# A change to a kernel

A Trainium2 kernel in raw Bass. Each change is traced through the code before it is run; then its result is given, and at the end why.

## The inputs

From the reference program:

~~~python
D_MODEL = 1024
BATCH = 1
SEQ = 512
DEPTH = 1
D_MIX = D_MODEL
ATT_WIDTH = D_MIX // 2
POOL_WIDTH = D_MIX - ATT_WIDTH
HEAD_DIM = 64
N_HEADS = ATT_WIDTH // HEAD_DIM
IDX_HEADS = 4
IDX_DIM = 64
IDX_ROPE_DIM = 32
INDEX_TOPK = 256
POOL_WINDOWS = (2, 4, 8, 16)
N_POOL_GROUPS = len(POOL_WINDOWS)
POOL_CH = POOL_WIDTH // N_POOL_GROUPS
D_FF = 2816
ROPE_THETA = 10000.0
NORM_EPS = 1e-6
Q_BLOCK = 128
IN_SPLITS = (ATT_WIDTH, ATT_WIDTH, ATT_WIDTH, IDX_HEADS * IDX_DIM, IDX_DIM, IDX_HEADS, POOL_WIDTH)
IN_COLS = sum(IN_SPLITS)
GRID_W = 64
CTX_LEN = 256
A_HEADS = 8
A_KV_HEADS = 2
A_GROUPS = A_HEADS // A_KV_HEADS
B_HEADS = 8
B_KV_HEADS = 2
B_GROUPS = B_HEADS // B_KV_HEADS
WINDOW = 128
BLOCK = 128
CONV_WIDTH = 3
LN_EPS = 1e-5
QK_EPS = 1e-6
N_MOD = 6
DEEPNORM_ALPHA = (2.0 * DEPTH) ** 0.25
DEEPNORM_BETA = (8.0 * DEPTH) ** -0.25
OFF_QA = 0
OFF_KA = OFF_QA + A_HEADS * HEAD_DIM
OFF_VA = OFF_KA + A_KV_HEADS * HEAD_DIM
OFF_QB = OFF_VA + A_KV_HEADS * HEAD_DIM
def setup_inputs(seed=0):
    out = dict(first_inputs(seed))
    for name, value in second_inputs(seed + 1).items():
        if name != "x":
            out[name + "_2"] = value
    return out
def setup_inputs(seed=0):
    import zlib
    import numpy as np
    out = dict(_drawn_inputs(seed))
    spreads = {}
    factors = {'ffn1_norm': 4.541,
     'mix_norm': 3.858,
     'q_norm': 8.0,
     'k_norm': 8.0,
     'ffn2_norm': 7.579,
     'ctx_2': 8.0,
     'c_ctx_2': 4.854,
     'b_mod_2': 6.121,
     'b_in_2': 8.0,
     'attn_sink_2': 8.0,
     'q_norm_g_2': 8.0,
     'k_norm_g_2': 8.0,
     'w_branch_a_2': 2.715,
     'w_branch_b_2': 3.194,
     'ln1_b_2': 2.873,
     'conv_b_2': 8.0,
     'ln2_b_2': 2.851}
    for name, (base, spread) in spreads.items():
        noise = np.random.default_rng([zlib.crc32(name.encode()), seed]).standard_normal(out[name].shape)
        drawn = base * np.exp(spread * noise) if base else spread * noise
        out[name] = jnp.asarray(drawn.astype(out[name].dtype))
    for name, factor in factors.items():
        out[name] = (out[name] * factor).astype(out[name].dtype)
    return out
~~~

## The kernel

This version passes the check below. Parts that the changes do not touch are left out, as marked.

~~~python
from contextlib import ExitStack
import numpy as np
import concourse.bass as bass
from concourse import mybir
F32 = mybir.dt.float32
F32R = mybir.dt.float32r
I32 = mybir.dt.int32
ALU = mybir.AluOpType
ACT = mybir.ActivationFunctionType
AX_X = mybir.AxisListType.X
P = 128
D = 1024
S = 512
KT = D // P
ST = S // P
FF = 2816
NF = FF // P
CTX = 256
CT = CTX // P
HS = S // 2
DH = 64
NH = 8
ATT = NH * DH
NKV = 2
# ... lines 25 to 30 left out
RMS_EPS, QK_EPS, LN_EPS = 1e-6, 1e-6, 1e-5
IDX_SCALE = (IDX_HEADS ** -0.5) * (IDX_DIM ** -0.5)
ALPHA = 2.0 ** 0.25
# ... lines 34 to 39 left out
SLOTS = 4
SLAB = 8 * P
# ... lines 42 to 49 left out
VEC = {"ffn1_norm": (0, 0, 8), "mix_norm": (0, 8, 8), "ffn2_norm": (0, 16, 8), "b_mod": (0, 24, 48),
# ... lines 51 to 62 left out
    before = np.where(col >= row, np.float32(0), neg)
    after = np.where(col <= row, np.float32(0), neg)
# ... lines 65 to 70 left out
        for where, half in parts:
# ... lines 72 to 84 left out
        self.engine, self.sem, self.n, self.links = engine, sem, 0, 0
    def link(self, instruction):
        instruction.then_inc(self.sem, 1)
        self.n, self.links = self.n + 1, self.links + 1
        self.engine.wait_ge(self.sem, self.n)
# ... lines 90 to 111 left out
def _build(nc, t, stack):
    stages = []
    def stage(name, slabs, width, sources):
        base = sum(s["slabs"] for s in stages)
# ... lines 116 to 122 left out
        for n, (f0, nf) in enumerate(PARTS_OF[name]):
# ... lines 124 to 152 left out
    stage_of = {s["name"]: s for s in stages}
    nxt = {a["name"]: b for a, b in zip(stages, stages[1:])}
    by_act = {"idx", "pool", "q", "k", "v", "gates"}
    drain_base, totals = {}, {"v": KT, "a": 0}
# ... lines 157 to 166 left out
    def at(name, where, cols, dt=F32):
        room, first = where
        base, size = first_byte[room]
        assert (first + cols) * 4 <= size, (name, room)
        return nc.alloc_sbuf_tensor_at(name, [P, cols], dt, offset=base + first * 4)
# ... lines 172 to 177 left out
    actH = at("actH", ("act", 0), KT * S, F32R)
    actL = at("actL", ("act", KT * S), KT * S, F32R)
    hidH = at("hidH", ("hid", 0), KT * S, F32R)
    hidL = at("hidL", ("hid", KT * S), KT * S, F32R)
    raw = sb("raw", SLOTS * SLAB)
    wH = sb("wH", SLOTS * SLAB, F32R)
    wL = sb("wL", SLOTS * SLAB, F32R)
    const = sb("const", N_CONST)
    cols = sb("cols", 4 * P)
    ones = sb("ones", P)
# ... lines 188 to 190 left out
    rB = at("rB", ("stats", 0), S)
    acc = at("acc", ("stats", S), S)
    sq = at("sq", ("stats", 2 * S), S)
    rn = sb("rn", ST)
    small = sb("small", 4 * 64)
    modc = sb("modc", 48)
# ... lines 197 to 215 left out
    ln_col = sb("ln_col", 2 * KT)
    ln_mean = sb("ln_mean", 4 * ST)
    ln_out = sb("ln_out", 2 * KT)
# ... lines 219 to 221 left out
    ident = cv("ident")
    def col(name, n):
        g, first, _ = VEC[name]
# ... lines 225 to 263 left out
    attnB = at("attnB", ("free", ST * ATT), ST * ATT)
    mA = at("mA", ("free", 2 * ST * ATT), S)
    mB = at("mB", ("free", 2 * ST * ATT + S), S)
    cg = at("cg", ("free", 0), 2 * S)
    cu = at("cu", ("free", 2 * S), 2 * S)
    h3 = at("h3", ("free", 6 * S), S)
    sq2 = at("sq2", ("free", 4 * S), 2 * S)
    dev = at("dev", ("free", 10 * S), 2 * S)
# ... lines 272 to 277 stand in the diff
    x_in = [sem(f"x_in{n}") for n in range(2 * ST)]
    vec_in, const_in, misc_in, ctx_in, bias_in = sem("vec_in"), sem("const_in"), sem("misc_in"), sem("ctx_in"), sem("bias_in")
    tables_in = sem("tables_in")
    raw_in = [sem(f"raw_in{j}") for j in range(SLOTS)]
# ... lines 282 to 284 left out
    lo_ready = sem("lo_ready")
    slab_done = sem("slab_done")
    drained_v, drained_a = sem("drained_v"), sem("drained_a")
# ... lines 288 to 291 left out
    act_hi = sem("act_hi")
    act_ready = sem("act_ready")
    hid_ready = sem("hid_ready")
    sq_ready = sem("sq_ready")
    acc_done = sem("acc_done")
    row_sum, rn_ready, row_bcast = sem("row_sum"), sem("rn_ready"), sem("row_bcast")
# ... lines 298 to 311 left out
    logit, probs, prob_T, probT_a, probT_v, pv, attn_out = (sem(n) for n in (
        "logit", "probs", "prob_T", "probT_a", "probT_v", "pv", "attn_out"))
    sink_sum, sink_exp = sem("sink_sum"), sem("sink_exp")
# ... lines 315 to 322 stand in the diff
    half_done, half_drained = sem("half_done"), sem("half_drained")
    fin_v, gb_in, stored = sem("fin_v"), sem("gb_in"), sem("stored")
    def units1():
# ... lines 326 to 358 left out
    lower, upper = slice(0, DH), slice(DH, P)
# ... lines 360 to 364 left out
    TURN_BANK = [4, 5, 6, 7, 4, 5] + [n % 8 for n in range(K_TURNS, len(TURNS2))]
    ACC_TOTAL = [KT, 2 * KT, 3 * KT, 5 * KT, 6 * KT]
# ... lines 367 to 377 stand in the diff
    V_TURNS = [sum(nb > 1 for nb in blocks_of[:n]) for n in range(len(blocks_of) + 1)]
    GROUPS1, GROUPS2 = len(group1) // NH, len(group2) // NH
# ... lines 380 to 386 left out
    def tile(buf, n, w=S):
        return buf[:, bass.ds(n * w, w)]
    def bank(b, w=512, first=0):
        return ps[:, b, first:first + w]
    def turned(n):
        what, branch, h, q = TURNS2[n]
        own, other = (lower, upper) if branch == 0 else (upper, lower)
        src = ps[own, TURN_BANK[n], :].rearrange("p (m s) -> p m s", m=2 if what == "c" else 4)
        if what == "q":
            into = (qA, qB)[branch][:].rearrange("p (m s) -> p m s", m=NH)[:, 4 * h:4 * h + 4, q * P:(q + 1) * P]
            return src, into[own], into[other], None
        high, low = ((b[:].rearrange("p (v s) -> p v s", v=NKV)) for b in ((kHA, kHB)[branch], (kLA, kLB)[branch]))
        if what == "c":
# ... lines 400 to 405 stand in the diff
    def rotate(E, link, v, tmp, heads, groups, half, cos, sin, last=None):
        w = groups * 2 * half
# ... lines 408 to 422 left out
        else:
            ins.then_inc(last, 1)
# ... lines 425 to 427 left out
        link = chain.link
# ... lines 429 to 435 left out
    def _(sp):
        for half in range(2):
# ... lines 438 to 440 left out
        def slab(st, i, j, first=False):
# ... lines 442 to 447 left out
        def slabs(st, first, end):
            def body(i):
                for j in range(SLOTS):
                    slab(st, i, j)
            loop(sp, first, end, body)
        for st in stages:
# ... lines 454 to 483 left out
    def _(pool):
# ... lines 485 to 490 left out
        def lows(st, i, then=None):
# ... lines 492 to 500 left out
        link = chain.link
# ... lines 502 to 522 left out
        for st in stages:
# ... lines 524 to 538 left out
    def _(pe):
        def product(out, a, b, first, last):
            return nc.tensor.matmul(out, a, b, start=first, stop=last)
        def split_product(out, wh, wl, xh, xl, first, last):
            product(out, wh, xh, first, False)
            product(out, wh, xl, False, False)
            return product(out, wl, xh, False, last)
# ... lines 546 to 555 left out
        def feature_tiles(name, opH, opL, ready, K=KT, drained=drained_v, after=None, late=None, peel=0, during=None, tail=None,
                          first=None):
            st = stage_of[name]
            def body(i):
                for j in range(SLOTS):
                    pe.wait_ge(lo_ready, (i * 4 + (st["base"] + j + 1)) * 2)
                    pe.wait_ge(drained, i * 4 + (drain_base[name] + j - 3))
                    for k in range(K):
                        if j == 0:
                            pe.wait_ge(ready[0], ready[1] + k + 1)
                        a = j * SLAB + k * P
                        mm = split_product(bank(j), wH[:, a:a + P], wL[:, a:a + P],
                                           opH[:, k * S:(k + 1) * S], opL[:, k * S:(k + 1) * S], k == 0, k == K - 1)
                        if during and (i, j, k) == (1, 0, 3):
                            during()
                    mm.then_inc(slab_done, 1)
                    if after and isinstance(i, int):
                        after(i, j)
                    if tail and isinstance(i, int):
                        tail(j)
                    if late and j == 1 and not (isinstance(i, int) and i == 0):
                        late(i - 1)
            for i in range(peel):
                if i == 0 and first:
                    first()
                else:
                    body(i)
            loop(pe, peel, st["its"] - (1 if tail else 0), body)
            if tail:
                body(st["its"] - 1)
        def token_tiles(name, width, bank0, before, after=None):
            st = stage_of[name]
            before()
            for j in range(SLOTS):
                pe.wait_ge(lo_ready, (st["base"] + j + 1) * 2)
                for kk in range(2):
                    k, a = 2 * j + kk, j * SLAB + kk * width
                    for q in range(ST):
                        xh, xl = (b[:, k * S + q * P:k * S + (q + 1) * P] for b in (actH, actL))
# ... lines 595 to 608 left out
        for k in range(KT):
            if k >= 4:
                pe.wait_ge(act_ready, k - 3)
# ... lines 612 to 616 left out
            if k == 0:
                pe.wait_ge(gain_in, 16)
                nc.tensor.transpose(bank(7, KT), vec_rows[0:KT, 0:P], ident[0:KT, 0:KT]).then_inc(gain_T, 1)
        def first_slabs():
            for j, k0, k1, then in ((0, 0, 4, None), (1, 0, 4, vector_turns), (0, 4, 8, None), (1, 4, 8, None),
                                    (2, 0, 8, lambda: spread_rows(0)), (3, 0, 8, None)):
                if k0 == 0:
                    pe.wait_ge(lo_ready, (j + 1) * 2)
                for k in range(k0, k1):
                    if j == 0:
                        pe.wait_ge(act_ready, k + 1)
                    a = j * SLAB + k * P
                    mm = split_product(bank(j), wH[:, a:a + P], wL[:, a:a + P],
                                       actH[:, k * S:(k + 1) * S], actL[:, k * S:(k + 1) * S], k == 0, k == KT - 1)
                if k1 == KT:
                    mm.then_inc(slab_done, 1)
                if then:
                    then()
        def natural(n, tiles, ready):
            half, q = n // ST, n % ST
            for k in range(4):
# ... lines 638 to 646 stand in the diff
                for k in range(K):
                    if j == 0:
                        pe.wait_ge(ready[0], ready[1] + k + 1)
# ... lines 650 to 655 stand in the diff
                    if half == 0:
# ... lines 657 to 678 stand in the diff
                sums = mod_hook(name, n) if (name, n) in MOD_FIRST else None
                if name == "f1" and n == 2:
# ... lines 681 to 689 stand in the diff
                              during=during if n == 2 else None, peel=1 if sums or during and n == 2 else 0)
        def norm_hook(n):
            def after(i, j):
# ... lines 693 to 723 left out
        st = stage_of["ctxkv"]
        for j in range(SLOTS):
            pe.wait_ge(lo_ready, (st["base"] + j + 1) * 2)
            for kk in range(4):
# ... lines 728 to 730 left out
                for q in range(CT):
# ... lines 732 to 734 left out
                    xh, xl = (c[k // 4][:, at_k + q * P:at_k + (q + 1) * P] for c in (hcH, hcL))
# ... lines 736 to 765 left out
        st = stage_of["pool"]
# ... lines 767 to 861 left out
        def turn2(n):
            what, branch, h, q = TURNS2[n]
            before = [m for m in range(n) if TURN_BANK[m] == TURN_BANK[n]]
# ... lines 865 to 888 left out
        pe.wait_ge(drained_v, drain_base["proj2"])
        feature_tiles("gates", actH, actL, (act_ready, 3 * KT), drained=drained_a, tail=key_turns)
# ... lines 891 to 901 left out
        def merge(i):
            for j in range(SLOTS):
                pe.wait_ge(lo_ready, (i * 4 + (stage_of["merge"]["base"] + j + 1)) * 2)
                pe.wait_ge(drained_v, i * 4 + (drain_base["merge"] + j - 3))
                for k in range(KT):
                    if j == 0:
                        pe.wait_ge(act_ready, 4 * KT + KT)
                    a = j * SLAB + k * P
                    mm = split_product(bank(j + 4 * (k // 4)), wH[:, a:a + P], wL[:, a:a + P],
# ... lines 911 to 938 stand in the diff
        chain = Chain(act, a_step)
        link = chain.link
        act.dma_start(ident, t["const"][:, 0:P]).then_inc(const_in, 16)
        act.wait_ge(cleared, 1)
        act.dma_start(vec_rows[0:KT, 0:P], vec_sources[0][1].rearrange("(r c) -> r c", c=P)).then_inc(gain_in, 16)
        def load_mod(chunk, first=False):
# ... lines 945 to 950 left out
        def split(st, i, j):
            if st is None:
                return
            a, w = j * SLAB, st["width"]
            act.wait_ge(raw_in[j], i * (16 * st["dmas"]) + 16 * (st["raw"] + st["dmas"]))
            if st["name"] != "f1_up0" or not isinstance(i, int):
                act.wait_ge(slab_done, i * 4 + (st["base"] + j - 3))
            for b in (a, a + w // 2):
                nc.scalar.activation(wH[:, b:b + w // 2], raw[:, b:b + w // 2], ACT.Copy).then_inc(hi_ready, 1)
        def slabs(name, per, drain, finish=None):
            st = stage_of[name]
            def body(i, then, k):
                for j in range(SLOTS):
                    drain(i, j)
                    split(then, k, j)
                if finish:
                    finish(i)
            chain.loop(0, st["its"] - 1, per, lambda i: body(i, st, i + 1))
            links = chain.links
            body(st["its"] - 1, nxt.get(name), 0)
            assert chain.links - links == per
# ... lines 972 to 1026 left out
        def token_stage(name, bank0, into, width, wait=None):
# ... lines 1028 to 1072 left out
        for n in range(2 * ST):
            into, q = (qT1, kT1)[n // ST], n % ST
# ... lines 1075 to 1109 left out
        def modulated(i, j):
            m = i * 4 + j
            act.wait_ge(drained_v, i * 4 + (drain_base["f2_down2"] + j + 1))
            nc.scalar.activation(tile(actH, m), tile(x, m), ACT.Identity, scale=modc[:, bass.ds(m + 8, 1)],
                                 bias=modc[:, bass.ds(m, 1)]).then_inc(act_hi, 1)
# ... lines 1115 to 1119 left out
        def gate(i, j):
            act.wait_ge(slab_done, i * 4 + (stage_of["gates"]["base"] + j + 1))
            nc.scalar.activation(tile(gates, i * 4 + j), bank(j), ACT.Sigmoid,
                                 bias=col("b_gate", i * 4 + j)).then_inc(drained_a, 1)
        def turned_high(n):
            act.wait_ge(q2_T, max(n, 1) + 1)
            src, high, _, copy = turned(n)
# ... lines 1127 to 1134 left out
        slabs("gates", 0, gate_and_keys)
        for n in range(4, len(TURNS2)):
            turned_high(n)
        attention(group2, len(group1), prob2, probT2)
        for k in range(KT):
# ... lines 1140 to 1162 stand in the diff
                buf = (cg, cu)[j % 2][:, (j // 2) * S:(j // 2 + 1) * S]
                act.wait_ge(slab_done, i * 4 + (stage_of[name]["base"] + j + 1))
                act.wait_ge(hid_ready, i * 2 + (2 * (NF + KT) + PARTS3[n0][0] + j // 2 - 1))
                nc.scalar.activation(buf, bank(j), ACT.Identity, scale=col("conv_w1", chan),
                                     bias=col("conv_b", chan)).then_inc(conv_c, 1)
                if j % 2:
                    gbuf = cg[:, (j // 2) * S:(j // 2 + 1) * S]
                    act.wait_ge(drained_v, i * 4 + (drain_base[name] + j))
# ... lines 1171 to 1175 left out
        for q in range(ST):
            act.wait_ge(fin_T, q + 1)
            nc.scalar.activation(out_block(q), bank(4 + q), ACT.Copy, accum_out=ssq[:, q:q + 1]).then_inc(fin_sum, 1)
# ... lines 1179 to 1188 left out
    def _(dve):
        chain = Chain(dve, v_step)
        link = chain.link
        V = nc.vector
        def rsqrt(out, v, w, last=None):
            a = small[:, 64:64 + w]
            link(V.tensor_scalar(out.bitcast(I32), v.bitcast(I32), 1, None, ALU.logical_shift_right))
            link(V.tensor_scalar(out.bitcast(I32), out.bitcast(I32), -1.0, RSQRT_MAGIC, ALU.mult, ALU.add))
            for step in range(3):
                link(V.tensor_tensor(a, out, out, ALU.mult))
                link(V.scalar_tensor_tensor(a, a, -0.5, v, ALU.mult, ALU.mult))
                ins = V.scalar_tensor_tensor(out, a, 1.5, out, ALU.add, ALU.mult)
                if step == 2 and last is not None:
                    ins.then_inc(last[0], 1)
                    dve.wait_ge(*last)
                else:
                    link(ins)
# ... lines 1206 to 1214 left out
        def add_term(term, count):
            V.tensor_tensor(acc[:], acc[:], term, ALU.add).then_inc(acc_done, 1)
            dve.wait_ge(acc_done, count)
# ... lines 1218 to 1278 left out
        def last_down(name, scale, gain, act0, hi0, sq0, acc0):
            st, d0 = stage_of[name], drain_base[name]
            link(V.memset(acc[:], 0.0))
            def body(i):
                for j in range(SLOTS):
                    m = i * 4 + j
                    dve.wait_ge(slab_done, i * 4 + (st["base"] + j + 1))
                    V.scalar_tensor_tensor(tile(x, m), bank(j), scale, tile(x, m), ALU.mult, ALU.add).then_inc(drained_v, 1)
                    dve.wait_ge(drained_v, i * 4 + (d0 + j + 1))
                    dve.wait_ge(act_hi, i * 4 + (hi0 + j + 1))
                    V.scalar_tensor_tensor(tile(actL, m), tile(x, m), col(gain, m), tile(actH, m).bitcast(F32),
                                           ALU.mult, ALU.subtract).then_inc(act_ready, 1)
                    dve.wait_ge(sq_ready, i * 4 + (sq0 + j + 1))
                    add_term(sq[:], i * 4 + (acc0 + j + 1))
            chain.loop(0, 2, 0, body)
            dve.wait_ge(act_ready, act0 + KT)
# ... lines 1295 to 1318 left out
        for n, (f0, nf) in enumerate(PARTS):
# ... lines 1320 to 1395 left out
        def pick(q, first=0, end=TOPK // 8):
# ... lines 1397 to 1404 left out
        def head_scales(n, out, last=None):
# ... lines 1406 to 1417 left out
        def attention(units, n0, prob, probT):
            def logits(n):
# ... lines 1420 to 1426 left out
                V.tensor_tensor_reduce(out=prob[:, (n % 3) * 768:][:, 0:u["W"]], in0=src, in1=u["mask"],
                                       scale=-(DH ** -0.5), scalar=start, op0=ALU.add, op1=ALU.min,
# ... lines 1429 to 1471 left out
        for n, (f0, nf) in enumerate(PARTS):
# ... lines 1473 to 1487 left out
        st, d0 = stage_of["f2_down2"], drain_base["f2_down2"]
        def modulated(i):
            for j in range(SLOTS):
                m = i * 4 + j
                dve.wait_ge(slab_done, i * 4 + (st["base"] + j + 1))
                V.scalar_tensor_tensor(tile(x, m), bank(j), 0.5, tile(x, m), ALU.mult, ALU.add).then_inc(drained_v, 1)
                dve.wait_ge(drained_v, i * 4 + (d0 + j + 1))
                link(V.tensor_scalar(h[:], tile(x, m), modc[:, bass.ds(m + 8, 1)], modc[:, bass.ds(m, 1)],
                                     ALU.mult, ALU.add))
                dve.wait_ge(act_hi, i * 4 + (3 * KT + j + 1))
# ... lines 1498 to 1503 stand in the diff
            dve.wait_ge(slab_done, stage_of[f"proj{g}"]["base"] + SLOTS)
            for q in range(ST):
                V.tensor_tensor(nat[:, q * 1536 + g * 512:][:, 0:512], bank((4, 0, 4)[g] + q),
                                bias2[:, g * 512:(g + 1) * 512], ALU.add).then_inc(drained_v, 1)
        dve.wait_ge(drained_v, drain_base["merge"])
        HB = NH + NKV
        for q in range(ST):
            a = q * 1536
            xa = nat[:, a:a + HB * DH].rearrange("p (h d) -> p h d", d=DH)
# ... lines 1513 to 1521 left out
        for q in range(ST):
# ... lines 1523 to 1526 left out
            for n, first, heads in ((0, 0, NH), (1, NH, NKV)):
                last = q2_rot if q == ST - 1 and n == 1 else None
                rotate(V, link, xb[:, first:first + heads, :], tC[:, 0:heads * DH].rearrange("p (h d) -> p h d", d=DH),
                     heads, 2, DH // 4, gained(n, 0, q), gained(n, 1, q), last=last)
        for n in range(len(TURNS2)):
            src, high, low, copy = turned(n)
# ... lines 1533 to 1535 left out
            V.tensor_tensor(low, src, high.bitcast(F32), ALU.subtract).then_inc(q2_lo, 1)
        dve.wait_ge(q2_lo, len(TURNS2))
        attention(group2, len(group1), prob2, probT2)
        for k in range(KT):
            dve.wait_ge(at_hi, 4 + k + 1)
            V.tensor_tensor(tile(actL, k), bank(k), tile(actH, k).bitcast(F32), ALU.subtract).then_inc(act_ready, 1)
        def merge(i):
            for j in range(SLOTS):
                m = i * 4 + j
                dve.wait_ge(slab_done, i * 4 + (stage_of["merge"]["base"] + j + 1))
                link(V.tensor_tensor(mA[:], bank(j), tile(gates, m), ALU.mult))
                V.tensor_tensor(mB[:], bank(4 + j), tile(gates, m + 8), ALU.mult).then_inc(drained_v, 1)
                dve.wait_ge(drained_v, i * 4 + (drain_base["merge"] + j + 1))
                link(V.tensor_tensor(mA[:], mA[:], mB[:], ALU.add))
                link(V.tensor_scalar(tile(hidH, m), mA[:], 1.0, None, ALU.mult))
                V.tensor_tensor(tile(hidL, m), mA[:], tile(hidH, m).bitcast(F32), ALU.subtract).then_inc(hid_ready, 1)
                dve.wait_ge(hid_ready, i * 4 + (2 * NF + KT + j + 1))
        chain.loop(0, 2, 12, merge)
        def gated_tile(name, i, j, gate0):
            m = i * 4 + j
# ... lines 1556 to 1604 stand in the diff
        link(V.tensor_scalar(ln_out[:, KT:], b0, ALPHA, None, ALU.mult))
# ... lines 1606 to 1624 stand in the diff
            before = 2 * f0
            for j in range(SLOTS):
                chan = i * 2 + (f0 + j // 2 + (NF if j % 2 else 0))
                buf = (cg, cu)[j % 2][:, (j // 2) * S:(j // 2 + 1) * S]
                dve.wait_ge(conv_c, i * 4 + (before + j + 1))
                link(V.scalar_tensor_tensor(buf[:, 1:S], bank(j, S - 1), col("conv_w0", chan), buf[:, 1:S],
# ... lines 1631 to 1633 left out
                if j % 2:
                    q = j // 2
                    dve.wait_ge(drained_v, i * 4 + (d + j + 1))
                    dve.wait_ge(silu_ready, i * 2 + (2 * NF + f0 + q + 1))
                    link(V.tensor_tensor(h3[:], cg[:, q * S:(q + 1) * S], buf, ALU.mult))
                    link(V.tensor_scalar(tile(hidH, i * 2 + q), h3[:], 1.0, None, ALU.mult))
                    V.tensor_tensor(tile(hidL, i * 2 + q), h3[:], tile(hidH, i * 2 + q).bitcast(F32),
                                    ALU.subtract).then_inc(hid_ready, 1)
# ... lines 1642 to 1657 stand in the diff
        def final_mean(q0):
            for q in (q0, q0 + 1):
                dve.wait_ge(fin_T, ST + q + 1)
                V.tensor_tensor_reduce(out=out_block(ST + q), in0=bank(4 + q),
                                       in1=zero[:, 0:1].broadcast_to([P, S]), scale=1.0, scalar=0.0,
                                       op0=ALU.add, op1=ALU.add, accum_out=rest[:, q:q + 1]).then_inc(fin_copy, 1)
            dve.wait_ge(fin_copy, q0 + 2)
            two = slice(q0, q0 + 2)
# ... lines 1666 to 1671 left out
        def final_rn(q0):
            two = slice(q0, q0 + 2)
            link(V.tensor_tensor(m2[:, two], md[:, two], md[:, two], ALU.mult))
            dve.wait_ge(fin_sq, ST + q0 + 2)
            link(V.scalar_tensor_tensor(var[:, two], squares[0][:, two], LN_EPS, squares[1][:, two], ALU.add, ALU.add))
            link(V.tensor_tensor(var[:, two], var[:, two], m2[:, two], ALU.subtract))
            rsqrt(rn[:, two], var[:, two], 2)
        def last_block(q, half):
            o = out_block(half * ST + q)
# ... lines 1681 to 1702 stand in the diff
        final_rn(2)
        for q in range(1, ST):
            for half in range(2):
# ... lines 1706 to 1726 left out
~~~

## The check

Each version is built for the chip and then run in the instruction-level simulator with its race detector on. The run must end, and the outputs must be finite and agree with the reference within bounds. A version can fail by a data race, a semaphore race, a deadlock, NaN or inf, wrong values, a read of memory that it has not written, or a refusal by the build. The simulator fills memory that was never written with NaN and refuses most reads of bytes that still belong to an earlier tile. The race detector takes semaphore waits and drains, with what follows from them, as order. Queue order serves between TensorE's matmuls and transposes, except in the row-tile case below; on another engine it does not order a compute instruction's write after an earlier compute instruction's read, whatever the distance. It also counts as data races, when nothing orders them, two engines on one PSUM bank and 32-partition quadrant, reads included; two matmuls from different row tiles of one tiling mode into one bank and quadrant; and two Pool instructions in which different Q7 cores both read or both write the same 16 partitions, the cores being counted from each operand's start partition. A wait on an engine's compute instruction covers its earlier compute instructions. Most reads of SBUF or PSUM bytes last written under another tensor's name are refused, padding included.

## Change 1, to the kernel above

~~~diff
--- before.py
+++ after.py
@@ -272,6 +272,7 @@
     ln2_gB = at("ln2_gB", ("kv", 0), D)
     ln2_bB = at("ln2_bB", ("kv", D), D)
     out_nat = at("out_nat", ("free", 8 * S), ST * D)
+    aff = at("aff", ("free", 8 * S), 2 * HS)
     ps = stack.enter_context(nc.psum_tensor("ps", [P, 8, 512], F32))
     def sem(name):
         return stack.enter_context(nc.semaphore(name))
@@ -315,8 +316,8 @@
     low_zero = sem("low_zero")
     at_T, at_hi, at_lo = sem("at_T"), sem("at_hi"), sem("at_lo")
     gate_ready = sem("gate_ready")
-    sq_summed = sem("sq_summed")
     mean_sum, centred, scaled, shifted = sem("mean_sum"), sem("centred"), sem("scaled"), sem("shifted")
+    normed_x, sq_added = sem("normed_x"), sem("sq_added")
     conv_c, conv_act = sem("conv_c"), sem("conv_act")
     fin_T, fin_sum, fin_mean, fin_sq, fin_copy = (sem(n) for n in (
         "fin_T", "fin_sum", "fin_mean", "fin_sq", "fin_copy"))
@@ -367,11 +368,7 @@
     MOD_FIRST = {("f1", 1): 0, ("f1", 2): 4, ("f2", 0): 7, ("f2", 1): 11}
     ACT_BEFORE = {"f1": 0, "f2": 2 * KT, "f3": 5 * KT}
     SILU_BEFORE = {f"f{a}_up{n}": NF * (a - 1) + f0 for a in (1, 2) for n, (f0, _) in enumerate(PARTS)}
-    LN_STEPS = (("x", 0), ("x", 1), ("x", 2), ("x", 3), ("c", 0), ("d", 0), ("d", 1), ("s", 0),
-                ("x", 4), ("d", 2), ("s", 1), ("d", 3), ("s", 2), ("x", 5), ("d", 4), ("s", 3), ("d", 5), ("s", 4),
-                ("x", 6), ("d", 6), ("s", 5), ("u", 7), ("d", 7), ("s", 6), ("a", 7), ("s", 7))
-    SQUARES_IN_SLAB = ((0, 1), (2, 3), (4, 5), (6,))
-    SUMMED = {k: sum(what in "xas" for what, _ in LN_STEPS[:n + 1]) for n, (s_, k) in enumerate(LN_STEPS) if s_ == "s"}
+    SQUARED = [(k, 0, S) for k in range(4)] + [(k, half * HS, HS) for half in range(2) for k in range(4, KT)]
     MISC_DMAS = 7
     blocks_of = [u["W"] // P for u in group1 + group2]
     BY_ACT = [max(1, nb // 2) for nb in blocks_of]
@@ -400,6 +397,10 @@
             return src, high[own, :, 0:CTX], low[own, :, 0:CTX], high[other, :, 0:CTX]
         src = ps[own, TURN_BANK[n], :]
         return src, high[own, h, CTX:], low[own, h, CTX:], high[other, h, CTX:]
+    def part(buf, e):
+        return buf[:, (e % 2) * S + SQUARED[e][1]:][:, 0:SQUARED[e][2]]
+    def half_of(buf, k, half):
+        return buf[:, k * S + half * HS:][:, 0:HS]
     def out_block(n):
         return out_nat[:, (n % ST) * D + (n // ST) * 512:][:, 0:512]
     block = stack.enter_context(nc.Block())
@@ -638,9 +639,8 @@
                 pe.wait_ge(*ready(k))
                 mm = nc.tensor.transpose(bank(4 + q, P, k * P), x[:, (4 * half + k) * S + q * P:][:, 0:P], ident)
             mm.then_inc(fin_T, 1)
-        def halves_down(ready, K):
-            st = stage_of["f3_down2"]
-            d0 = drain_base["f3_down2"]
+        def token_halves(name, ready, K, seen, early, hook):
+            st, d0 = stage_of[name], drain_base[name]
             for j in range(SLOTS):
                 pe.wait_ge(lo_ready, (st["base"] + j + 1) * 2)
                 pe.wait_ge(drained_v, d0 + j - 3)
@@ -650,6 +650,7 @@
                     a = j * SLAB + k * P
                     mm = split_product(bank(j), wH[:, a:a + P], wL[:, a:a + P],
                                        hidH[:, k * S:(k + 1) * S], hidL[:, k * S:(k + 1) * S], k == 0, k == K - 1)
+                    early(j, k)
                 mm.then_inc(slab_done, 1)
             for half in range(2):
                 for j in range(SLOTS):
@@ -657,22 +658,47 @@
                         pe.wait_ge(lo_ready, (st["base"] + 4 + j + 1) * 2)
                         pe.wait_ge(drained_v, d0 + j + 1)
                     else:
-                        pe.wait_ge(half_drained, j + 1)
+                        pe.wait_ge(half_drained, seen + j + 1)
                     for k in range(K):
-                        a, b = j * SLAB + k * P, k * S + half * HS
+                        a = j * SLAB + k * P
                         mm = split_product(bank(j, HS, half * HS), wH[:, a:a + P], wL[:, a:a + P],
-                                           hidH[:, b:b + HS], hidL[:, b:b + HS], k == 0, k == K - 1)
-                    mm.then_inc(half_done, 1)
-                    if half == 0 and j in (1, 2):
-                        for q in (2 * j - 2, 2 * j - 1):
-                            natural(q, range(4), lambda k: (drained_v, d0 + k + 1))
-                    if half == 1 and j == 1:
-                        for q in range(2):
-                            pe.wait_ge(fin_sum, q + 1)
-                            natural(ST + q, range(4), lambda k: (half_drained, k + 1))
+                                           half_of(hidH, k, half), half_of(hidL, k, half), k == 0, k == K - 1)
+                    mm.then_inc(slab_done if half else half_done, 1)
+                    hook(half, j)
+        def last_down(ready, K):
+            d0 = drain_base["f3_down2"]
+            def hook(half, j):
+                if half == 0 and j in (1, 2):
+                    for q in (2 * j - 2, 2 * j - 1):
+                        natural(q, range(4), lambda k: (drained_v, d0 + k + 1))
+                if half == 1 and j == 1:
+                    for q in range(2):
+                        pe.wait_ge(fin_sum, q + 1)
+                        natural(ST + q, range(4), lambda k: (half_drained, 4 + k + 1))
+            token_halves("f3_down2", ready, K, 4, lambda j, k: None, hook)
             for q in range(2, ST):
                 pe.wait_ge(fin_sum, q + 1)
-                natural(ST + q, range(4), lambda k: (half_drained, 4 + k + 1))
+                natural(ST + q, range(4), lambda k: (drained_v, d0 + 4 + k + 1))
+        def third_slabs():
+            st, d0 = stage_of["f3_up0"], drain_base["f3_up0"]
+            for half in range(2):
+                for js in ((0, 1, 2), (3,)):
+                    for k in range(KT):
+                        for j in js:
+                            if half == 0 and k == 0:
+                                pe.wait_ge(lo_ready, (st["base"] + j + 1) * 2)
+                                pe.wait_ge(drained_v, d0 + j - 3)
+                            if j == 0:
+                                pe.wait_ge(act_ready, 5 * KT + half * KT + k + 1)
+                            a = j * SLAB + k * P
+                            mm = split_product(bank(j, HS, half * HS), wH[:, a:a + P], wL[:, a:a + P],
+                                               half_of(actH, k, half), half_of(actL, k, half), k == 0, k == KT - 1)
+                            if half == 1 and k == KT - 1:
+                                mm.then_inc(slab_done, 1)
+                    if half == 0 and js == (0, 1, 2):
+                        moments(1)
+                    if half == 0 and js == (3,):
+                        spread_moments(1)
         def up_down(name, hid0, first_hook, during=None):
             for n, (f0, nf) in enumerate(PARTS_OF[name]):
                 hooked = first_hook if n == 0 else None
@@ -681,9 +707,9 @@
                     context_turn()
                 feature_tiles(f"{name}_up{n}", actH, actL, (act_ready, ACT_BEFORE[name]), after=hooked,
                               peel=2 if (name, n) == ("f2", 1) else 1 if n == 0 or sums else 0, late=sums,
-                              first=first_slabs if (name, n) == ("f1", 0) else None)
+                              first={("f1", 0): first_slabs, ("f3", 0): third_slabs}.get((name, n)))
                 if (name, n) == ("f3", 2):
-                    halves_down((hid_ready, hid0 + f0), nf)
+                    last_down((hid_ready, hid0 + f0), nf)
                     continue
                 feature_tiles(f"{name}_down{n}", hidH, hidL, (hid_ready, hid0 + f0), K=nf,
                               after=(lambda i, j, nf=nf, sums=sums: (i, j) == (0, 1) and sums(nf // 2 - 1)) if sums else None,
@@ -911,28 +937,30 @@
                                        actH[:, k * S:(k + 1) * S], actL[:, k * S:(k + 1) * S], k % 4 == 0, k % 4 == 3)
                 mm.then_inc(slab_done, 1)
         loop(pe, 0, 2, merge)
-        def provisional_mean(n):
-            def during():
-                pe.wait_ge(acc_done, ACC_TOTAL[2 + n] + 4)
-                pe.wait_ge(drained_v, drain_base["out2"])
-                product(bank(4), ones[:], acc[:], True, True)
-                for q in range(ST):
-                    mm = product(ps[:, 5, 8 + q:9 + q], acc[:, q * P:(q + 1) * P], ones[:, 0:1], True, True)
-                mm.then_inc(mean_sum, 1)
-            return during
-        def moments(n):
-            pe.wait_ge(acc_done, ACC_TOTAL[3 + n])
+        def provisional_mean(j, k):
+            if (j, k) != (2, 6):
+                return
+            pe.wait_ge(acc_done, ACC_TOTAL[2] + 2)
+            pe.wait_ge(drained_v, drain_base["out2"])
+            product(bank(4), ones[:], acc[:], True, True)
             for q in range(ST):
+                mm = product(ps[:, 5, 8 + q:9 + q], acc[:, q * P:(q + 1) * P], ones[:, 0:1], True, True)
+            mm.then_inc(mean_sum, 1)
+        def moments(half):
+            pe.wait_ge(acc_done, ACC_TOTAL[2] + 4 * (half + 2))
+            pe.wait_ge(sq_added, 4 * (half + 2))
+            for q in (2 * half, 2 * half + 1):
                 product(ps[:, 5, q:q + 1], acc[:, q * P:(q + 1) * P], ones[:, 0:1], True, True)
                 mm = product(ps[:, 5, 4 + q:5 + q], sq[:, q * P:(q + 1) * P], ones[:, 0:1], True, True)
             mm.then_inc(row_sum, 1)
-        feature_tiles("out2", hidH, hidL, (hid_ready, 2 * (NF + KT) - KT), peel=1, during=provisional_mean(0))
-        moments(0)
-        pe.wait_ge(rn_ready, 4)
-        for q in range(ST):
-            product(bank(6, P, q * P), rn[:, q:q + 1].broadcast_to([P, P]), ident, True, True)
-            mm = product(bank(7, P, q * P), ln_mean[:, q:q + 1].broadcast_to([P, P]), ident, True, True)
-        mm.then_inc(row_bcast, 1)
+        def spread_moments(half):
+            pe.wait_ge(rn_ready, 4 + half)
+            for q in (2 * half, 2 * half + 1):
+                product(bank(6, P, q * P), rn[:, q:q + 1].broadcast_to([P, P]), ident, True, True)
+                mm = product(bank(7, P, q * P), ln_mean[:, q:q + 1].broadcast_to([P, P]), ident, True, True)
+            mm.then_inc(row_bcast, 1)
+        token_halves("out2", (hid_ready, 2 * (NF + KT) - KT), KT, 0, provisional_mean,
+                     lambda half, j: moments(0) if (half, j) == (1, 0) else spread_moments(0) if (half, j) == (1, 2) else None)
         up_down("f3", 2 * (NF + KT), None)
     @block.scalar
     def _(act):
@@ -1140,23 +1168,42 @@
             act.wait_ge(at_T, 4 + k + 1)
             nc.scalar.activation(tile(actH, k), bank(k), ACT.Copy).then_inc(at_hi, 1)
         slabs("merge", 0, nothing)
-        def ln_squares(n, ks):
-            for k in ks:
-                act.wait_ge(centred, n * KT + k + 1)
-                if k >= 2:
-                    act.wait_ge(acc_done, ACC_TOTAL[2] + SUMMED[k - 2])
-                nc.scalar.activation(tile(sq2, k % 2), tile(dev, k % 2), ACT.Square).then_inc(sq_ready, 1)
-        def ln_drain(n):
-            return lambda i, j: ln_squares(n, SQUARES_IN_SLAB[j]) if i == 1 else None
-        slabs("out2", 0, ln_drain(0))
-        ln_squares(0, (7,))
-        for k in range(KT):
-            act.wait_ge(scaled, k + 1)
-            if k >= 2:
-                act.wait_ge(act_ready, 5 * KT + k - 1)
-            for into, done in ((tile(dev, k % 2), shifted), (tile(actH, k), act_hi)):
-                nc.scalar.activation(into, tile(x, k), ACT.Identity, scale=ln_col[:, k:k + 1],
+        def square(e):
+            act.wait_ge(centred, e + 1)
+            if e >= 2:
+                act.wait_ge(sq_added, e - 1)
+            nc.scalar.activation(part(sq2, e), part(dev, e), ACT.Square).then_inc(sq_ready, 1)
+        def affine(n):
+            half, k = n // KT, n % KT
+            act.wait_ge(normed_x, n + 1)
+            if n >= 2:
+                act.wait_ge(act_ready, 5 * KT + n - 1)
+            for into, done in ((aff[:, (n % 2) * HS:][:, 0:HS], shifted), (half_of(actH, k, half), act_hi)):
+                nc.scalar.activation(into, half_of(x, k, half), ACT.Identity, scale=ln_col[:, k:k + 1],
                                      bias=ln_col[:, KT + k:KT + k + 1]).then_inc(done, 1)
+        out2, third = stage_of["out2"], stage_of["f3_up0"]
+        split(out2, 1, 0)
+        split(out2, 1, 1)
+        square(0)
+        split(out2, 1, 2)
+        square(1)
+        split(out2, 1, 3)
+        for e in range(2, 8):
+            square(e)
+        split(third, 0, 0)
+        square(8)
+        split(third, 0, 1)
+        square(9)
+        split(third, 0, 2)
+        affine(0)
+        affine(1)
+        square(10)
+        split(third, 0, 3)
+        affine(2)
+        affine(3)
+        square(11)
+        for n in range(4, 2 * KT):
+            affine(n)
         def conv(name, n0):
             def drain(i, j):
                 chan = i * 2 + (PARTS3[n0][0] + j // 2 + (NF if j % 2 else 0))
@@ -1498,6 +1545,8 @@
                 V.tensor_tensor(tile(actL, m), h[:], tile(actH, m).bitcast(F32), ALU.subtract).then_inc(act_ready, 1)
                 dve.wait_ge(act_ready, i * 4 + (3 * KT + j + 1))
         chain.loop(0, 2, 4, modulated)
+        for k in range(KT):
+            V.tensor_scalar(tile(x, k), tile(x, k), ALPHA, None, ALU.mult).then_inc(scaled, 1)
         gained_tables(cv("cos2"), cv("sin2"), gain2, 2, DH // 4)
         dve.wait_ge(bias_in, 16)
         for g in range(3):
@@ -1556,49 +1605,18 @@
             dve.wait_ge(slab_done, i * 4 + (stage_of[name]["base"] + j + 1))
             V.scalar_tensor_tensor(tile(x, m), bank(j), modc[:, bass.ds(m + gate0, 1)], tile(x, m),
                                    ALU.mult, ALU.add).then_inc(drained_v, 1)
-        def residual_tile(name, i, j, gate0, buf, scale):
-            m = i * 4 + j
-            dve.wait_ge(slab_done, i * 4 + (stage_of[name]["base"] + j + 1))
-            V.tensor_scalar(buf[:], bank(j), modc[:, bass.ds(m + gate0, 1)], None, ALU.mult).then_inc(drained_v, 1)
-            dve.wait_ge(drained_v, i * 4 + (drain_base[name] + j + 1))
-            link(V.scalar_tensor_tensor(tile(x, m), tile(x, m), scale, buf[:], ALU.mult, ALU.add))
+        def half_tile(name, half, j, gate0, seen):
+            m = 4 + j
+            xh = half_of(x, m, half)
+            if half:
+                dve.wait_ge(slab_done, stage_of[name]["base"] + m + 1)
+            else:
+                dve.wait_ge(half_done, seen + j + 1)
+            V.scalar_tensor_tensor(xh, bank(j, HS, half * HS), modc[:, gate0 + m:gate0 + m + 1], xh,
+                                   ALU.mult, ALU.add).then_inc(drained_v if half else half_drained, 1)
         def residual(name, gate0):
             chain.loop(0, 2, 0, lambda i: [gated_tile(name, i, j, gate0) for j in range(SLOTS)])
             dve.wait_ge(drained_v, drain_base[name] + KT)
-        def residual_norm(n, name, gate0, buf, scale):
-            before, base = ACC_TOTAL[2 + n], 3 * KT + n * KT
-            mu, c, md, shift = (ln_mean[:, g * ST:(g + 1) * ST] for g in range(4))
-            link(V.memset(acc[:], 0.0))
-            for what, k in LN_STEPS:
-                if what in "xu":
-                    residual_tile(name, k // 4, k % 4, gate0, buf, scale)
-                if what in "xa":
-                    before += 1
-                    add_term(tile(x, k), before)
-                if what == "c":
-                    dve.wait_ge(mean_sum, n + 1)
-                    if n == 0:
-                        link(V.memset(sq[:], 0.0))
-                    link(V.tensor_scalar(c, ps[:, 5, 8:8 + ST], 2.0, None, ALU.mult))
-                    link(V.tensor_scalar(rB[:], bank(4), 2.0, None, ALU.mult))
-                if what == "d":
-                    if k >= 2:
-                        dve.wait_ge(sq_ready, base + k - 1)
-                    V.tensor_tensor(tile(dev, k % 2), tile(x, k), rB[:], ALU.subtract).then_inc(centred, 1)
-                if what == "s" and n == 0:
-                    before += 1
-                    dve.wait_ge(sq_ready, base + k + 1)
-                    V.tensor_tensor(sq[:], sq[:], tile(sq2, k % 2), ALU.add).then_inc(acc_done, 1)
-                    dve.wait_ge(acc_done, before)
-            dve.wait_ge(row_sum, 3 + n)
-            link(V.tensor_copy(mu, ps[:, 5, 0:ST]))
-            link(V.tensor_tensor(md, mu, c, ALU.subtract))
-            link(V.tensor_tensor(md, md, md, ALU.mult))
-            link(V.scalar_tensor_tensor(small[:, 0:ST], ps[:, 5, 4:4 + ST], LN_EPS, md, ALU.add, ALU.subtract))
-            rsqrt(rn[:], small[:, 0:ST], ST)
-            V.scalar_tensor_tensor(shift, mu, -1.0, rn[:], ALU.mult, ALU.mult).then_inc(rn_ready, 1)
-            dve.wait_ge(rn_ready, 4 + n)
-        residual_norm(0, "out2", 16, mA, ALPHA)
         s2 = modc[:, 32:40]
         g0, b0 = (cols[:, VEC[n][1]:VEC[n][1] + KT] for n in ("ln1_g", "ln1_b"))
         link(V.tensor_scalar(ln_out[:, 0:KT], g0, ALPHA, None, ALU.mult))
@@ -1606,19 +1624,114 @@
         link(V.tensor_tensor(ln_col[:, 0:KT], g0, s2, ALU.mult))
         link(V.tensor_tensor(ln_col[:, KT:], b0, s2, ALU.mult))
         link(V.tensor_tensor(ln_col[:, KT:], ln_col[:, KT:], modc[:, 24:32], ALU.add))
+        base, acc0 = 3 * KT, ACC_TOTAL[2]
+        mu, c, md = (ln_mean[:, g * ST:(g + 1) * ST] for g in range(3))
+        def centre(e):
+            k, first, w = SQUARED[e]
+            if e >= 2:
+                dve.wait_ge(sq_ready, base + e - 1)
+            V.tensor_tensor(part(dev, e), x[:, k * S + first:][:, 0:w], rB[:, first:first + w],
+                            ALU.subtract).then_inc(centred, 1)
+        def add_square(e):
+            _, first, w = SQUARED[e]
+            dve.wait_ge(sq_ready, base + e + 1)
+            V.tensor_tensor(sq[:, first:first + w], sq[:, first:first + w], part(sq2, e), ALU.add).then_inc(sq_added, 1)
+            dve.wait_ge(sq_added, e + 1)
+        def first_tile(k):
+            gated_tile("out2", 0, k, 16)
+            dve.wait_ge(drained_v, drain_base["out2"] + k + 1)
+            add_term(tile(x, k), acc0 + k + 1)
+        def second_tile(half, j):
+            half_tile("out2", half, j, 16, 0)
+            if half:
+                dve.wait_ge(drained_v, drain_base["out2"] + 4 + j + 1)
+            else:
+                dve.wait_ge(half_drained, j + 1)
+        def add_half(half, j):
+            a = acc[:, half * HS:][:, 0:HS]
+            V.tensor_tensor(a, a, half_of(x, 4 + j, half), ALU.add).then_inc(acc_done, 1)
+            dve.wait_ge(acc_done, acc0 + 4 * (half + 1) + j + 1)
+        def moments(half):
+            two = slice(2 * half, 2 * half + 2)
+            dve.wait_ge(row_sum, 3 + half)
+            link(V.tensor_copy(mu[:, two], ps[:, 5, 2 * half:2 * half + 2]))
+            link(V.tensor_tensor(md[:, two], mu[:, two], c[:, two], ALU.subtract))
+            link(V.tensor_tensor(md[:, two], md[:, two], md[:, two], ALU.mult))
+            link(V.scalar_tensor_tensor(small[:, two], ps[:, 5, 4 + 2 * half:6 + 2 * half], LN_EPS, md[:, two],
+                                        ALU.add, ALU.subtract))
+            rsqrt(rn[:, two], small[:, two], 2, last=(rn_ready, 4 + half))
+        def normal(n):
+            half, k = n // KT, n % KT
+            xh = half_of(x, k, half)
+            link(V.tensor_tensor(xh, xh, bank(7, HS, half * HS), ALU.subtract))
+            V.tensor_tensor(xh, xh, bank(6, HS, half * HS), ALU.mult).then_inc(normed_x, 1)
+        def low(n):
+            half, k = n // KT, n % KT
+            dve.wait_ge(shifted, n + 1)
+            dve.wait_ge(act_hi, 4 * KT + n + 1)
+            V.tensor_tensor(half_of(actL, k, half), aff[:, (n % 2) * HS:][:, 0:HS], half_of(actH, k, half).bitcast(F32),
+                            ALU.subtract).then_inc(act_ready, 1)
+        link(V.memset(acc[:], 0.0))
+        link(V.memset(sq[:], 0.0))
+        dve.wait_ge(scaled, KT)
+        first_tile(0)
+        first_tile(1)
+        dve.wait_ge(mean_sum, 1)
+        link(V.tensor_scalar(c, ps[:, 5, 8:8 + ST], 4.0, None, ALU.mult))
+        link(V.tensor_scalar(rB[:], bank(4), 4.0, None, ALU.mult))
+        centre(0)
+        centre(1)
+        first_tile(2)
+        add_square(0)
+        centre(2)
+        first_tile(3)
+        add_square(1)
+        centre(3)
+        add_square(2)
+        for j in range(SLOTS):
+            second_tile(0, j)
+            centre(4 + j)
+            add_half(0, j)
+            add_square(3 + j)
+        add_square(7)
+        moments(0)
+        second_tile(1, 0)
+        centre(8)
+        add_half(1, 0)
+        second_tile(1, 1)
+        centre(9)
+        add_half(1, 1)
+        add_square(8)
         dve.wait_ge(row_bcast, 4)
-        for k in range(KT + 1):
-            if k < KT:
-                link(V.tensor_tensor(tile(x, k), tile(x, k), bank(7), ALU.subtract))
-                V.tensor_tensor(tile(x, k), tile(x, k), bank(6), ALU.mult).then_inc(scaled, 1)
-            if k:
-                dve.wait_ge(shifted, k)
-                dve.wait_ge(act_hi, 4 * KT + k)
-                V.tensor_tensor(tile(actL, k - 1), tile(dev, (k - 1) % 2), tile(actH, k - 1).bitcast(F32),
-                                ALU.subtract).then_inc(act_ready, 1)
-        dve.wait_ge(scaled, KT)
-        for k in range(KT):
-            link(V.tensor_scalar(tile(x, k), tile(x, k), ln_out[:, k:k + 1], ln_out[:, KT + k:KT + k + 1], ALU.mult, ALU.add))
+        normal(0)
+        normal(1)
+        low(0)
+        add_square(9)
+        second_tile(1, 2)
+        centre(10)
+        normal(2)
+        low(1)
+        normal(3)
+        low(2)
+        add_half(1, 2)
+        second_tile(1, 3)
+        centre(11)
+        add_square(10)
+        normal(4)
+        low(3)
+        add_half(1, 3)
+        add_square(11)
+        for n in range(5, KT):
+            normal(n)
+            low(n - 1)
+        low(KT - 1)
+        moments(1)
+        dve.wait_ge(row_bcast, 5)
+        for n in range(KT, 2 * KT):
+            normal(n)
+            if n > KT:
+                low(n - 1)
+        low(2 * KT - 1)
         def conv(i, n):
             name, (f0, nf) = f"f3_up{n}", PARTS3[n]
             s, d = stage_of[name], drain_base[name]
@@ -1642,16 +1755,14 @@
                     dve.wait_ge(hid_ready, i * 2 + (2 * (NF + KT) + f0 + q + 1))
         for n, (f0, nf) in enumerate(PARTS3):
             chain.loop(0, nf // 2, 8, lambda i, n=n: conv(i, n))
+            if n == 0:
+                for k in range(KT):
+                    link(V.tensor_scalar(tile(x, k), tile(x, k), ln_out[:, k:k + 1], ln_out[:, KT + k:KT + k + 1],
+                                         ALU.mult, ALU.add))
             if n < 2:
                 residual(f"f3_down{n}", 40)
         for j in range(SLOTS):
             gated_tile("f3_down2", 0, j, 40)
-        def half_tile(half, j):
-            m = 4 + j
-            part = x[:, m * S + half * HS:][:, 0:HS]
-            dve.wait_ge(half_done, half * 4 + j + 1)
-            V.scalar_tensor_tensor(part, bank(j, HS, half * HS), modc[:, 40 + m:41 + m], part,
-                                   ALU.mult, ALU.add).then_inc(half_drained, 1)
         total, c_bias, c_half, c_neg = ssq[:, 0:ST], ssq[:, 8:8 + ST], ssq[:, 12:12 + ST], ssq[:, 16:16 + ST]
         rest, md, m2, mu_neg = ssq[:, 20:20 + ST], ssq[:, 24:24 + ST], ssq[:, 28:28 + ST], ssq[:, 40:40 + ST]
         squares, var = (ssq[:, 32:32 + ST], ssq[:, 36:36 + ST]), small[:, 0:ST]
@@ -1681,22 +1792,22 @@
             V.scalar_tensor_tensor(o, o, rn[:, q:q + 1], ln2_bB[:, half * 512:half * 512 + 512],
                                    ALU.mult, ALU.add).then_inc(fin_v, 1)
         for j in range(SLOTS):
-            half_tile(0, j)
+            half_tile("f3_down2", 0, j, 40, 4)
         dve.wait_ge(fin_sum, ST)
         link(V.tensor_scalar(c_neg, total, -2.0 / D, None, ALU.mult))
         link(V.tensor_scalar(c_half, total, -1.0 / D, None, ALU.mult))
         V.tensor_scalar(c_bias, total, -2.0 * D ** -1.5, None, ALU.mult).then_inc(fin_mean, 1)
-        half_tile(1, 0)
-        half_tile(1, 1)
+        for j in range(2):
+            half_tile("f3_down2", 1, j, 40, 4)
         dve.wait_ge(gb_in, 32)
         final_mean(0)
         for half in range(2):
             gained_block(0, half)
         final_rn(0)
-        half_tile(1, 2)
+        half_tile("f3_down2", 1, 2, 40, 4)
         for half in range(2):
             last_block(0, half)
-        half_tile(1, 3)
+        half_tile("f3_down2", 1, 3, 40, 4)
         final_mean(2)
         for half, q in ((0, 1), (1, 1), (0, 2), (0, 3), (1, 2), (1, 3)):
             gained_block(q, half)
~~~

### Trace

1. Hunks in order.
- `aff` is added in room "free" at 8·S, 2·HS wide.
- `sq_summed` is dropped; `normed_x` and `sq_added` are added.
- `LN_STEPS` is replaced by `SQUARED` (12 entries); helpers `part` and `half_of` are added.
- PE: `halves_down` becomes `token_halves`, whose half 1 now increments `slab_done`, plus `last_down`. `third_slabs` is f3_up0's first trip. `provisional_mean`, `moments` and `spread_moments` use banks 4 to 7.
- ACT: `slabs("out2", …)` is replaced by a hand-written order of `split`, `square` and `affine`.
- DVE: x is scaled by ALPHA after `modulated`. out2's norm is unrolled by halves, the ln_out pass over x moves behind f3_up0's conv, and f3_down2 uses new counts.

2. Does `aff` collide with live bytes? It covers 8S to 9S, where `mA` lies (2·4·512 = 8S). `mA` is last used in DVE's merge, since `residual_tile` is gone. ACT first writes `aff` after `normed_x` ≥ 1, which covers DVE's earlier work. `sq2` (4S to 6S), `h3` (6S) and `dev` (10S) lie apart. `out_nat` overlaps it, but only in the final stage. Each slot is written whole before `low` reads it.

3. Is the early ALPHA scaling ordered? ACT's `modulated` reads x and increments `act_hi`; DVE waits for it in every trip. DVE's own read is linked. `dve.wait_ge(scaled, KT)` comes before `first_tile(0)`, and `scaled` now has only these eight increments. `gated_tile` then adds bank·gate to ALPHA·x, the old sum.

4. Are the splits complete? The old merge tail split out2's trip 0. The new code splits (out2,1,j), then (third,0,j), the same sequence as before. `split(out2,1,0)` needs `slab_done` base+1. `split(third,0,0)` needs base+8−3 = base+5, which is slab 4 after half 1, so both halves have read the weights.

5. Provisional mean. PE calls it at (j,k) = (2,6), waiting `acc_done` 24+2. DVE has done `first_tile(0)` and `first_tile(1)`, and waits `mean_sum` 1 before `first_tile(2)` writes acc. Thus acc is stable during the read. Two tiles of eight explain the factor 4.0. Bank 4 is free by `drained_v` ≥ drain_base["out2"].

6. First part of out2 as a schedule. ACT `square(0)` waits centred 1, which needs only `mean_sum`; PE gets there on weights split during merge. `centre(2)` waits `sq_ready` 24+1, and `square(2)` waits `sq_added` 1. Middle trip: `centre(5)` needs 24+4 (`square(3)`); `square(3)` needs centred 4 and `sq_added` 2, both issued earlier. `square(7)` needs centred 8 and `sq_added` 6, both met inside DVE's j = 3 trip or before. No cycle.

7. Are PSUM halves safe? PE half 0 into bank j waits `drained_v` d0+j+1; half 1 waits `half_drained` j+1, so DVE's read of the first half has ended before PE writes that bank. The start flag of half 1 clears the bank's bits; the Trainium skill's PSUM page says it clears bits and not data, and half 0's group is closed already. The values remain.

8. Moments 0. PE waits `acc_done` 24+8 and `sq_added` 8, after half 1, j = 0. DVE reaches both without any half 1 slab: four `second_tile(0,j)` and `add_square(7)`. `row_sum` becomes 3, and `rsqrt` raises `rn_ready` to 4. PE reads acc and sq columns 0 to 255; `add_half(1,·)` and later squares write columns 256 to 511, disjoint bytes.

9. Second part of out2.
- DVE waits `slab_done` base+5 and base+6, then `sq_ready` 24+9 in `add_square(8)`. ACT has `split(third,0,0)` first (base+5), so this is met.
- `row_bcast` 4 follows PE's half 1, j = 2.
- `low(0)` needs `affine(0)`, which stands behind `square(9)` (centred 10, already made) and `split(third,0,2)` (base+7, already made).
- `low(2)` needs `affine(2)` behind `square(10)` (centred 11 by `centre(10)`, `sq_added` 9) and `split(third,0,3)` (base+8). PE reaches that last one with `half_drained` 4, with no need of DVE's later work.
- `square(11)` needs centred 12 and `sq_added` 10; DVE issues both before it needs `affine(4)`.

10. `affine` slots: n ≥ 2 waits `act_ready` 40+n−1, that is `low(n−2)`, the last reader of slot n%2. For n = 15 that is 54, from `low(13)`. `low(n)` waits `shifted` n+1 and `act_hi` 32+n+1, so both ACT outputs are finished.

11. Does `normal` overwrite x under a reader? The `centre` reads are followed through `centred`, `square` and `sq_ready` in `add_square`; acc reads have `acc_done` waits. For half 1, `add_square(11)` and `add_half(1,3)` precede `normal(8)`. In `normal`, the subtraction is linked before the multiplication. The last multiplication is ordered for DVE through `normed_x`, ACT and `act_hi`. Each instruction takes one PSUM input.

12. `third_slabs`. At half 0, bank j waits `drained_v` d0+j−3, that is out2's 5+j, its second half. k waits `act_ready` 40+k+1. `moments(1)` needs `acc_done` 36 and `sq_added` 12, issued before DVE's `moments(1)`. DVE's bank 5 read from half 0 is earlier than those increments. `spread_moments(1)` needs `rn_ready` 5, after `normal(7)`, so banks 6 and 7 have no reader. Half 1 waits 48+k+1. `slab_done` rises in order j = 0, 1, 2, 3, once each, after both halves. Banks 0 to 3 have no conv reader before that.

13. Squares: `part` for e = 8 uses slot 0, columns 256 to 511. `square(8)` waits `sq_added` 7, and the older full-width use, e = 2, was added long before. `centre(8)` waits `sq_ready` 24+7. Every read part was written under `dev` or `sq2`.

14. Moved ln_out pass. ACT's reads of x are covered by the `shifted` and `act_hi` waits in `low(15)`. It precedes `residual("f3_down0")`, and its operations are linked. ln_col is linked before any `normed_x`.

15. f3_down2. out2 left `half_done` and `half_drained` at 4. DVE waits 4+j+1 for half 0, and `slab_done` base+4+j+1 for half 1. PE's first `natural` for the upper tiles waits `half_drained` 4+k+1, the last two `drained_v` d0+4+k+1. All agree with `half_tile`'s choice of semaphore.

16. Names: `md` and `part` are rebound or removed only after their use here. Waits on the half counters in lines left out cannot be checked. Semaphores grow by one in all.

17. Nothing found fails. The riskiest access is PE's read of acc and sq for half 0 beside DVE's half 1 updates; the split columns and `pe.wait_ge(sq_added, 4 * (half + 2))` close it. The forecast is a pass, with remaining doubt in unprinted waits.

Verdict before the run: it passes the check (chance of passing: 84 in 100).

### Result

The version passed the check. It also gave the right result on a Trainium2 chip.

## Why change 1 passed

A near version deadlocked:

~~~text
DeadlockException: Deadlock detected!
simulate(): machine quiescent with 36 timeline(s) still parked — deadlock:
  core 0 I-12726: parked on SemWait { wait: SyncWait { sync_type: semaphore, id: 196, ant_name: Some("normed_x"), wait_mode: sem_ge_imm, wait_value: Some(9), wait_reg: None }, receive_overhead_ns: 4 }
  core 0 I-16709: parked on SemWait { wait: SyncWait { sync_type: semaphore, id: 140, ant_name: Some("row_sum"), wait_mode: sem_ge_imm, wait_value: Some(4), wait_reg: None }, receive_overhead_ns: 7 }
[cut]
~~~

From that version to this one:

~~~diff
--- before.py
+++ after.py
@@ -1725,6 +1725,6 @@
             normal(n)
             low(n - 1)
+        low(KT - 1)
         moments(1)
-        low(KT - 1)
         dve.wait_ge(row_bcast, 5)
         for n in range(KT, 2 * KT):
~~~

The closest call is the hand-over from the first token half to the second in f3_up0. On PE, `third_slabs` calls `moments(1)` only after the loop over `k` for slabs 0 to 2, which holds `pe.wait_ge(act_ready, 5 * KT + half * KT + k + 1)`. At half 0, k = 7 that is 48. `act_ready` reaches 48 with DVE's `low(7)`, the eighth increment after 40. DVE's `moments(1)` waits `row_sum` 3 + 1 = 4, which PE's `moments(1)` raises. So `low(KT - 1)` must stand before `moments(1)` on DVE, and it does here.

The near version had the two lines swapped. Its message shows one wait on `row_sum` 4, which is DVE's `moments(1)`, and one on `normed_x` 9, which is ACT's `affine(8)`: ACT had finished `affine(7)`, but `normal(8)` stands behind the blocked `moments(1)`. PE's own wait is in the cut part; it is likely `act_ready` 48. The cycle is DVE for `row_sum`, PE for `act_ready`, with the increment behind DVE's own wait.

The rule comes from the code: an engine cannot reach an increment placed behind a wait that depends on it. The simulator's message confirms it. The passing version also ran right on the chip.

The trace in hindsight. The forecast was right. Step 12 came nearest: it has the half 0 wait `act_ready` 40+k+1 and PE's `moments(1)`, but orders DVE's `moments(1)` only after `acc_done` 36 and `sq_added` 12. It never says that `low(7)`, which makes `act_ready` 48, precedes it; that order is the one the near version broke. Step 17 names the acc and sq column split as the riskiest access instead. Step 16 admits waits on the half counters in left-out lines; the pass settles that doubt for this version.

To carry over. When a change splits a stage into halves whose producer engine later waits for the consumer's result, list every wait the consumer passes before that result and check that the producer issues each matching increment, the last trip's included, ahead of its own wait.
